# A change to a kernel

A Trainium2 kernel in Tile. Each change is traced through the code before it is run; then its result is given, and at the end why.

## The inputs

From the reference program:

~~~python
D_MODEL = 1024
BATCH = 1
SEQ = 2048
DEPTH = 2
DEC_BATCH = 8
DEC_SEQ = 16
PAST_LEN = 1024
CHUNK = 64
N_MIXERS = 2
N_S5 = (DEPTH + 1) // 2
N_GDN = DEPTH // 2
EPS = 1e-6
S5_WIDTH = D_MODEL
S5_GROUP = 16
S5_GROUPS = S5_WIDTH // S5_GROUP
S5_STATE = 64
GDN_DK = 128
GDN_DV = 128
GDN_QK_HEADS = D_MODEL // 256
GDN_V_HEADS = 2 * GDN_QK_HEADS
GDN_QK_WIDTH = GDN_QK_HEADS * GDN_DK
GDN_V_WIDTH = GDN_V_HEADS * GDN_DV
GDN_CONV = 4
GDN_CONV_CH = 2 * GDN_QK_WIDTH + GDN_V_WIDTH
GDN_IN = GDN_CONV_CH + GDN_V_WIDTH + 2 * GDN_V_HEADS
kernel_name = "s5_gdn_hybrid_stream_step"
F32 = jnp.float32
_drawn_inputs = setup_inputs
def setup_inputs(seed: int = 0) -> dict:
    key = jax.random.key(seed)
    ks = iter(jax.random.split(key, 40))
    def nrm(shape, s):
        return jax.random.normal(next(ks), shape, F32) * s
    def unif(shape, lo, hi):
        return jax.random.uniform(next(ks), shape, F32, minval=lo, maxval=hi)
    D, E, G, P = D_MODEL, S5_WIDTH, S5_GROUPS, S5_STATE
    lam_im = jnp.broadcast_to(jnp.pi * jnp.arange(P, dtype=F32), (N_S5, G, P))
    dt = jnp.exp(unif((N_GDN, GDN_V_HEADS), math.log(1e-3), math.log(1e-1)))
    return {
        "x_prompt": nrm((BATCH, SEQ, D), 1.0),
        "x_sample": nrm((DEC_BATCH, DEC_SEQ, D), 1.0),
        "c_prompt": nrm((BATCH, D), 1.0),
        "c_sample": nrm((DEC_BATCH, D), 1.0),
        "state_s5_re": nrm((N_S5, DEC_BATCH, G, P), 0.1),
        "state_s5_im": nrm((N_S5, DEC_BATCH, G, P), 0.1),
        "state_gdn": nrm((N_GDN, DEC_BATCH, GDN_V_HEADS, GDN_DK, GDN_DV), 0.1),
        "state_gdn_conv": nrm((N_GDN, DEC_BATCH, GDN_CONV - 1, GDN_CONV_CH), 1.0),
        "norm_g": 1.0 + nrm((DEPTH, D), 0.02),
        "w_ada": nrm((DEPTH, D, 3 * D), 0.5 * D ** -0.5),
        "b_ada": nrm((DEPTH, 3 * D), 0.02),
        "s5_w_in": nrm((N_S5, D, 2 * E), D ** -0.5),
        "s5_log_step": unif((N_S5, G), math.log(1e-3), math.log(1e-1)),
        "s5_lambda_re": -0.5 + nrm((N_S5, G, P), 0.01),
        "s5_lambda_im": lam_im + nrm((N_S5, G, P), 0.01),
        "s5_b_re": nrm((N_S5, G, P, S5_GROUP), (2 * S5_GROUP) ** -0.5),
        "s5_b_im": nrm((N_S5, G, P, S5_GROUP), (2 * S5_GROUP) ** -0.5),
        "s5_c_re": nrm((N_S5, G, S5_GROUP, P), 0.5),
        "s5_c_im": nrm((N_S5, G, S5_GROUP, P), 0.5),
        "s5_d": nrm((N_S5, E), 1.0),
        "s5_w_glu": nrm((N_S5, E, E), E ** -0.5),
        "s5_b_glu": nrm((N_S5, E), 0.02),
        "s5_w_out": nrm((N_S5, E, D), E ** -0.5),
        "gdn_w_in": nrm((N_GDN, D, GDN_IN), D ** -0.5),
        "gdn_conv_w": nrm((N_GDN, GDN_CONV, GDN_CONV_CH), 0.5),
        "gdn_a_log": jnp.log(unif((N_GDN, GDN_V_HEADS), 1.0, 16.0)),
        "gdn_dt_bias": dt + jnp.log(-jnp.expm1(-dt)),
        "gdn_norm_g": 1.0 + nrm((N_GDN, GDN_DV), 0.02),
        "gdn_w_out": nrm((N_GDN, GDN_V_WIDTH, D), GDN_V_WIDTH ** -0.5),
        "final_g": 1.0 + nrm((D,), 0.02),
    }
def setup_inputs(seed=0):
    import zlib
    import numpy as np
    out = dict(_drawn_inputs(seed))
    spreads = {}
    factors = {'s5_lambda_re': 10.687, 's5_b_glu': 57.365, 'gdn_norm_g': 28.315, 'final_g': 8.354}
    for name, (base, spread) in spreads.items():
        noise = np.random.default_rng([zlib.crc32(name.encode()), seed]).standard_normal(out[name].shape)
        drawn = base * np.exp(spread * noise) if base else spread * noise
        out[name] = __import__('jax').numpy.asarray(drawn.astype(out[name].dtype))
    for name, factor in factors.items():
        out[name] = (out[name] * factor).astype(out[name].dtype)
    return out
~~~

## The kernel

This version passes the check below. Parts that the changes do not touch are left out, as marked.

~~~python
import math
from contextlib import ExitStack
import numpy as np
import concourse.bass as bass
import concourse.tile as tile
from concourse import mybir
from concourse._compat import with_exitstack
from concourse.masks import make_identity
F32 = mybir.dt.float32
F32R = mybir.dt.float32r
I32 = mybir.dt.int32
AF = mybir.ActivationFunctionType
ALU = mybir.AluOpType
PSUM = bass.MemoryType.PSUM
DRAM = bass.MemoryType.DRAM
P = 128
# ... lines 17 to 34 left out
def bc(ap, axis, n):
    a = ap.unsqueeze(axis)
    shape = list(a.shape)
    shape[axis] = n
    return a.broadcast_to(shape)
# ... lines 40 to 42 left out
def kernel_body(ctx: ExitStack, tc: tile.TileContext, I, O, upto="Z"):
# ... lines 44 to 57 left out
    T, V, S, G, SY = (Engine(e) for e in (nc.tensor, nc.vector, nc.scalar, nc.gpsimd, nc.sync))
# ... lines 59 to 108 left out
    def load_w(hi, lo, src, raw, after=(), E=V):
# ... lines 110 to 136 left out
        V.tensor_scalar(p, r, cf[8], cf[7], op0=ALU.mult, op1=ALU.add)
# ... lines 138 to 141 left out
        V.tensor_scalar(ki, ki, 127, None, op0=ALU.add)
        V.tensor_scalar(ki, ki, 23, None, op0=ALU.logical_shift_left)
        V.scalar_tensor_tensor(out, p, 1.0, ki.bitcast(F32), op0=ALU.add, op1=ALU.mult)
    def ada_steps(gi, pool, pps, mpool, mtag):
        c0, acc = gi * 2048, []
        def step(k):
# ... lines 148 to 156 left out
            for j in range(4):
                T.matmul(ps[32 * j:32 * j + 32, :], lhsT=cs[:, k, :], rhs=wt[j],
                         start=(k == 0), stop=(k == KC - 1), tile_position=(0, 32 * j))
# ... lines 160 to 171 left out
        return [lambda k=k: step(k) for k in range(KC)] + [finish]
# ... lines 173 to 192 left out
    with ExitStack() as pa:
        xp = pa.enter_context(tc.tile_pool(reuse_waits="tile", name="xp", bufs=3))
        sst = pa.enter_context(tc.tile_pool(reuse_waits="tile", name="sst", bufs=1))
# ... lines 196 to 215 left out
        def norm_r(acc, r=None, fold=False):
            ps = psn.tile([P, NCH], F32, tag="ms", name="ms")
            if fold:
                V.tensor_add(acc[:, 0], acc[:, 0], acc[:, 1])
            for hf in range(1 if fold else 2):
                T.matmul(ps, lhsT=onesd, rhs=acc[:, hf], start=(hf == 0), stop=(fold or hf == 1))
# ... lines 222 to 228 left out
        def norm_x(xt, fold=False):
            return norm_mul(xt, norm_r(norm_sq(xt), fold=fold))
# ... lines 231 to 255 left out
        fold = sst.tile([P, 9], F32, name="fold")
        V.tensor_add(fold, ident[:, 0:9], ident[:, 32:41])
        V.tensor_add(fold, fold, ident[:, 64:73])
        V.tensor_add(fold, fold, ident[:, 96:105])
# ... lines 260 to 286 left out
        def first_mod(k, wt):
            for kc in range(KC):
                j = kc % 4
                T.matmul(psm[32 * j:32 * j + 32, 0:256], lhsT=cs[:, kc, :], rhs=wt[kc // 4][:, j].rearrange("p w n -> p (w n)"),
                         start=(kc < 4), stop=(kc >= 4), tile_position=(0, 32 * j))
# ... lines 292 to 294 left out
        def first_scale(k, mA):
            psc = psn.tile([P, 2, 16], F32, tag="ms", name=f"psc{k}")
            for w in range(2):
                T.matmul(psc[:, w, 0:9], lhsT=mA[:, w * P:w * P + P], rhs=fold, start=True, stop=True)
# ... lines 299 to 317 left out
        for hf in range(2):
            SY.dma_start(xcur[:, 4 * hf:4 * hf + 4], I["xT"][512 * hf:512 * hf + 512, 0:NCH].rearrange("(k p) n -> p k n", p=P))
        wt, raws = load_mod(0), [load_raw(0), load_raw(1)]
        T.ordered = V.ordered = S.ordered = True
# ... lines 322 to 364 left out
        after = [V.last]
        T.ordered = V.ordered = S.ordered = False
# ... lines 367 to 377 left out
        for j, (q0, add) in enumerate(((0.25, math.pi / 2), (0.0, 0.0))):
# ... lines 379 to 436 left out
        def s5_tables(part):
            prs = slice(part * 4, part * 4 + 4)
            sp = sst.tile([P, 2, SPW], F32, tag="sp", name=f"sp{part}")
            pw = sp[:, :, PWO:BBO].rearrange("p b (l r n) -> p r b l n", l=2, r=3)
            pi, pr = pw[:, 0], pw[:, 1]
            pt1 = sst.tile([P, 2, 2, 4], F32, tag="pt1", name="pt1")
            pt2 = sst.tile([P, 2, 2, 4], F32, tag="pt2", name="pt2")
            G.memset(pr[:, :, :, 0], 1.0)
            G.memset(pi[:, :, :, 0], 0.0)
            for h, d in ((0, pr), (1, pi)):
                G.tensor_copy(d[:, :, :, 1], abar[:, h, prs].rearrange("p (b l) -> p b l", b=2))
            n = 1
            while n < 8:
                cmul(pr[:, :, :, n + 1:2 * n + 1], pi[:, :, :, n + 1:2 * n + 1],
                     pr[:, :, :, 1:n + 1], pi[:, :, :, 1:n + 1],
                     pr[:, :, :, n:n + 1].broadcast_to([P, 2, 2, n]),
                     pi[:, :, :, n:n + 1].broadcast_to([P, 2, 2, n]),
                     pt1[:, :, :, 0:n], pt2[:, :, :, 0:n], E=G)
                n *= 2
            G.tensor_scalar(pw[:, 2], pi, -1.0, None, op0=ALU.mult)
            E = nc.gpsimd if part else SY
            bb = sst.tile([P, 2, 4, 16], F32, tag="bb", name=f"bb{part}")
            for i in range(2):
                E.dma_start(bb[:, i], I["bN"][:, i, prs])
                E.dma_start(sp[:, :, CCO + 32 * i:CCO + 32 * i + 32], I["cN"][:, i, prs].rearrange("p (b l) c -> p b (l c)", b=2))
            tb = sst.tile([P, 4, 16], F32, tag="tb", name="tb")
            tb2 = sst.tile([P, 4, 16], F32, tag="tb2", name="tb2")
            ov = sp[:, :, BBO:BDO].rearrange("p b (r l c) -> p r b l c", r=2, l=2)
            for r, (x, y, op) in enumerate(((0, 1, ALU.subtract), (1, 0, ALU.add))):
                G.tensor_mul(tb, bb[:, x], bc(nr[:, prs], 2, 16))
                G.tensor_mul(tb2, bb[:, y], bc(ni[:, prs], 2, 16))
                G.tensor_tensor(ov[:, r], tb.rearrange("p (b l) c -> p b l c", b=2),
                                tb2.rearrange("p (b l) c -> p b l c", b=2), op=op)
            G.memset(sp[:, :, BDO:CCO], 0.0)
            bv = sp[:, :, BBO:BDO].rearrange("p b (q c) -> p b q c", c=16)
            dv = sp[:, :, BDO:CCO].rearrange("p b (q g c) -> p b q g c", g=2, c=16)
            for g2 in range(2):
                ln = slice(64 * g2, 64 * g2 + 64)
                G.tensor_copy(dv[ln, :, :, g2], bv[ln])
            for i in range(2):
                nc.gpsimd.dma_start(sp_d[2 * part + i], sp[:, i])
        def rot_table(part):
            prs = slice(2 * part, 2 * part + 2)
            tw = rtp.tile([P, 2, 2, SEG], F32, tag="tw", name=f"tw{part}")
            q1 = rtp.tile([P, 2, 64], F32, tag="q1", name="q1")
            q2 = rtp.tile([P, 2, 64], F32, tag="q2", name="q2")
            V.tensor_copy(tw[:, :, :, 0], gk[:, :, 0, prs].rearrange("p r g -> p g r"))
            for lv in range(7):
                n = 1 << lv
                cmul(tw[:, :, 0, n:2 * n], tw[:, :, 1, n:2 * n], tw[:, :, 0, 0:n], tw[:, :, 1, 0:n],
                     bc(gk[:, 0, lv, prs], 2, n), bc(gk[:, 1, lv, prs], 2, n),
                     q1[:, :, 0:n], q2[:, :, 0:n], E=V)
            nc.scalar.dma_start(tw_d[part], tw)
        ada = ada_steps(1, wr, psa, sp1, "sq") + ada_steps(2, wr, psa, sp1, "sq")
        for j in range(8):
            hh, hl = hcur
            T.ordered = j == 1
            for cb in range(8):
                if cb == 4:
                    if j < 7:
                        hcur = apply_mod(j + 1, xnext) if j else hnext
                    V.ordered = S.ordered = j == 0
                    if j < 6:
                        xn, xl = load_x(j + 2)
                        if j == 0:
                            xnext = norm_x(xn)
                    V.ordered = S.ordered = False
                    s5_tables(j)
                    SY.ordered = False
                    with later(after):
                        for i in range(3 * j, min(3 * j + 3, 16)):
                            rot_table(i)
                if j > 0:
                    ps = psd4.tile([P, NCH], F32, tag="d", name=f"pd{j}_{cb}")
# ... lines 511 to 517 stand in the diff
        wz_hi, wz_lo = pairs(wp, "wz")
        for cb in range(8):
            with tc.issue_after(xl):
                load_w(wz_hi[cb], wz_lo[cb], col_block(I["w_in0"], 8 + cb),
                       wr.tile([P, KC, P], F32, tag="r", name=f"wr1_{cb}"))
    if upto == "A":
        return dict(u_d=u_d, h0_d=h0_d, sp_d=sp_d, tw_d=tw_d)
    zst = {"n": 0}
    hp = pab.enter_context(tc.tile_pool(reuse_waits="tile", name="hpz", bufs=3))
    def load_h0(j):
        hh, hl = [], []
        for hf in range(2):
            xt = xz.tile([P, 4, NCH], F32, tag="x", name=f"hz{j}_{hf}")
            nc.sync.dma_start(xt, h0_d[j][512 * hf:512 * hf + 512].rearrange("(k p) n -> p k n", p=P))
            a, b = split_x(f"z{j}", xt, hf)
            hh, hl = hh + a, hl + b
        return hh, hl
    def z_block():
        j, cb = divmod(zst["n"], 8)
        zst["n"] += 1
        if cb == 0:
            zst["cur"] = zst.pop("next")
        if cb == 2 and j < 7:
            zst["next"] = load_h0(j + 1)
        hh, hl = zst["cur"]
        ps = psd.tile([P, NCH], F32, tag="d", name=f"pdz{j}_{cb}")
        mm3(ps, ks(wz_hi[cb]), ks(wz_lo[cb]), hh, hl)
        o = ev.tile([P, NCH], F32, tag="o", name=f"evz{j}_{cb}")
        S.copy(o, ps)
        nc.scalar.dma_start(z_d[j][cb], o)
    with ExitStack() as pb:
        ps5 = pb.enter_context(ExitStack())
        b2 = ps5.enter_context(tc.tile_pool(reuse_waits="tile", name="b2", bufs=2))
        b1 = ps5.enter_context(tc.tile_pool(reuse_waits="tile", name="b1", bufs=1))
        b3 = ps5.enter_context(tc.tile_pool(reuse_waits="tile", name="b3", bufs=3))
        ps_t = pb.enter_context(tc.tile_pool(reuse_waits="tile", name="ps_t", bufs=1, space=PSUM))
        ps_b = pb.enter_context(tc.tile_pool(reuse_waits="tile", name="ps_b", bufs=1, space=PSUM))
        ps_y = pb.enter_context(tc.tile_pool(reuse_waits="tile", name="ps_y", bufs=2, space=PSUM))
        stN = b1.tile([P, 32, 2, 8], F32, name="stN")
        nc.sync.dma_start(stN, I["stN"])
        ax = b1.tile([P, 32, 2, 8], F32, name="ax")
        ar_, ai_ = bc(a8[:, 0], 2, 8), bc(a8[:, 1], 2, 8)
        def advance(dst, src):
            axt = b1.tile([P, 32, 8], F32, tag="abtt", name="axt")
            G.tensor_mul(dst[:, :, 0], src[:, :, 0], ar_)
            G.tensor_mul(axt, src[:, :, 1], ai_)
            G.tensor_sub(dst[:, :, 0], dst[:, :, 0], axt)
            G.tensor_mul(dst[:, :, 1], src[:, :, 0], ai_)
            G.tensor_mul(axt, src[:, :, 1], ar_)
            G.tensor_add(dst[:, :, 1], dst[:, :, 1], axt)
        advance(ax, stN)
        fsp = b1.tile([P, 32, 2], F32, name="fsp")
        bs = b1.tile([P, 32, 2, 8, 2], F32, name="bs")
        fe = b1.tile([P, 2, 32, 2], F32, name="fe")
        def s5_setup(b):
            sp = b3.tile([P, SPW], F32, tag="sp", bufs=2, name=f"sp_{b}")
            nc.sync.dma_start(sp, sp_d[b])
            pw = sp[:, PWO:BBO].rearrange("p (l r n) -> p l r n", l=2, r=3)
            bbv = sp[:, BBO:BDO].rearrange("p (r l c) -> p r l c", r=2, l=2)
            bdv = sp[:, BDO:CCO].rearrange("p (r l m) -> p r l m", r=2, l=2)
            ccv = sp[:, CCO:SPW].rearrange("p (r l c) -> p r l c", r=2, l=2)
            abt = b1.tile([P, 2, 2, 8, 16], F32, tag="abt", name=f"abt{b}")
            tt = b1.tile([P, 2, 2, 9, 16], F32, tag="tt", name=f"abtt{b}")
            for l in range(2):
                V.tensor_mul(abt[:, l], bc(bc(bbv[:, 0, l], 1, 8), 1, 2), bc(pw[:, l, 0:2, 0:8], 3, 16))
                V.tensor_mul(tt[:, l, :, 0:8], bc(bc(bbv[:, 1, l], 1, 8), 1, 2), bc(pw[:, l, 1:3, 0:8], 3, 16))
            V.tensor_add(abt.rearrange("p l r n c -> p (l r) (n c)"), abt.rearrange("p l r n c -> p (l r) (n c)"),
                         tt.rearrange("p l r n c -> p (l r) (n c)")[:, :, 0:128])
            ab = b2.tile([P, 4, P], F32, tag="ab", name=f"ab{b}")
            pt = ps_t.tile([P, 4, P], F32, tag="t", name=f"abT{b}")
            for q in range(4):
                T.transpose(pt[:, q, :], abt[:, q // 2, q % 2].rearrange("p n c -> p (n c)"), ident)
            S.copy(ab, pt)
            ca = b3.tile([P, 2, 2, 9, 16], F32, tag="ca", bufs=2, name=f"ca{b}")
# ... lines 592 to 600 left out
            for l in range(2):
                for r in range(2):
                    T.matmul(pk[32 * l:32 * l + 32, :], lhsT=bdv[:, r, l],
                             rhs=ca[:, l, r, 0:8, :].rearrange("p n c -> p (n c)"), start=(r == 0), stop=(r == 1),
                             tile_position=(0, 32 * l))
# ... lines 606 to 621 left out
        def s5_main(b, u, tw, ca, ab, toe):
            prs = slice(2 * b, 2 * b + 2)
# ... lines 624 to 631 left out
            for pl in range(2):
                pb_ = ps_b.tile([P, 2, 512], F32, tag="b", name=f"pb{b}_{pl}")
                for ri in range(2):
                    for g2 in range(2):
                        T.matmul(pb_[64 * g2:64 * g2 + 64, ri, 0:NCH], lhsT=ab[:, 2 * pl + 1 - ri, 64 * g2:64 * g2 + 64],
                                 rhs=u[:, 2 * pl + g2], start=True, stop=True, tile_position=(0, 64 * g2))
# ... lines 638 to 669 left out
            for pl in range(2):
# ... lines 671 to 674 left out
                for r in range(2):
                    for wi, xi in ((0, 0), (0, 1), (1, 0)):
                        for i in range(2):
                            ln = slice(64 * i, 64 * i + 64)
                            i_ = T.matmul(pys[i], lhsT=ca[wi][ln, pl, r], rhs=xs[xi][ln, pl, r],
                                          start=False, stop=(r == 1 and wi == 1), tile_position=(64 * i, 0))
# ... lines 681 to 687 left out
        par = s5_setup(0)
        ld = s5_load(0)
        for b in range(16):
            nxt = (s5_load(b + 1), s5_setup(b + 1)) if b < 15 else None
            ends = s5_main(b, *ld, *par)
            if nxt:
                ld, par = nxt
# ... lines 695 to 715 left out
    with ExitStack() as px:
# ... lines 717 to 720 left out
        py = px.enter_context(ExitStack())
# ... lines 722 to 727 left out
        def rpool(es, nm, bufs):
            return es.enter_context(tc.tile_pool(reuse_waits="tile", name=nm, bufs=bufs, side="right"))
# ... lines 730 to 735 left out
        CG = (slice(0, 128), slice(128, 224), slice(224, NCH))
# ... lines 737 to 741 left out
        def split_h(h, s0, sn, src, E):
            for g in range(3):
                hv, lv = (slots(t, g)[:, s0:s0 + sn] for t in h)
                S.copy(hv, src[:, :, CG[g]])
                E.tensor_sub(lv, src[:, :, CG[g]], hv.bitcast(F32))
        def load_h(k, E=V):
            rows = slice(k * P, (k + 1) * P)
            parts = []
            if k in (1, 4):
                for s0, sn in ((2, 2), (4, 2), (6, 2), (1, 1)) if k == 1 else ((2, 3), (5, 3), (1, 1)):
                    if sn < 3:
                        xk = d3.tile([P, 2, NCH], F32, tag="ac", name=f"xk{k}_{s0}")[:, 0:sn]
                    else:
                        xk = wst.tile([P, 3, NCH], F32, tag="wh" if s0 == 2 else "wl", name=f"xk{k}_{s0}")
                    nc.sync.dma_start(xk, h_d[1][rows] if s0 == 1 else h_d[0][rows, s0 - 2:s0 - 2 + sn])
                    parts.append((s0, sn, xk))
            else:
# ... lines 759 to 762 left out
                nc.sync.dma_start(xk[:, 1:7], h_d[0][rows])
                nc.sync.dma_start(xk[:, 0:1], h_d[1][rows])
                parts.append((1, 7, xk))
            def split(h):
                for s0, sn, src in parts:
                    split_h(h, s0, sn, src, E)
            return split
        def c_load(j, after=()):
# ... lines 771 to 802 left out
        for j in range(8):
# ... lines 804 to 828 left out
            else:
                py.close()
                pc.close()
                cst2 = ctx.enter_context(tc.tile_pool(reuse_waits="tile", name="cst2", bufs=1, side="right"))
                sc = {n: cst2.tile([P, 17, 8], F32, name="sc_" + n) for n in ("cb", "nc2", "ku", "beta", "egl", "eg")}
                egls = cst2.tile([P, 8, 8], F32, name="egls")
# ... lines 835 to 888 left out
            for ob in range(8):
# ... lines 890 to 892 left out
                if ob % 4 == 3:
                    o4 = slice(ob - 3, ob + 1)
# ... lines 895 to 902 left out
    def epool(nm, bufs, **kw):
        return pe.enter_context(tc.tile_pool(reuse_waits="tile", name=nm, bufs=bufs, **kw))
    def epar(n):
        return eb if n % 2 else ea0
    def epx(n):
        return eb1 if n % 2 else ea0
    def h4(ap, hf):
        return ap[:, 4 * hf:4 * hf + 4]
    def load_x(n, t, loads_only=False):
        smp = t == 16
        kq = (eb1 if n == 1 else ea0).tile([P, 8, P], F32, tag="kq", name=f"ekq{t}")
        SY.dma_start(kq, kq_d[t])
        ra = None if smp else (eb1 if n % 2 else e1).tile([P, 8, P], F32, tag="ra", name=f"era{t}")
# ... lines 916 to 955 left out
    def k_turn(p, E=G):
        n, t, kq, kh = (p[i] for i in ("n", "t", "kq", "kh"))
        p["kup"] = kup = epar(n).tile([P, 8, P], F32, tag="kup", name=f"kup{t}")
        pk = pse.tile([P, 4, P], F32, tag="e", name=f"epk{t}")
        for h in range(4):
            T.transpose(pk[:, h, :], kq[:, h, :], ident)
        V.tensor_mul(kup.rearrange("p (h r) i -> p h r i", r=2), bc(pk, 2, 2),
                     bc(sc["ku"][:, t].rearrange("p (h r) -> p h r", r=2), 3, P))
        if kh is not None:
            p["kl"] = kl = eb1.tile([P, 8, P], F32R, tag="kq", name=f"ekl{t}")
            E.tensor_sub(kl, kq, kh.bitcast(F32))
    def k_prod(p):
        t, kq, kh, ra, rb = (p[i] for i in ("t", "kq", "kh", "ra", "rb"))
        pg = [pse.tile([P, 2, 2, P], F32, tag="e", name=f"epg{t}_{hf}") for hf in range(2)]
        for w in range(4):
            s = slice(w, w + 5, 4)
            mmk(pg[w // 2][:, w % 2], p, w, *((kq[:, s], None) if kh is None else (p["kl"][:, s], kh[:, s])))
        for w_, r_ in ((0, ra), (1, rb)):
            for hf in range(2) if r_ is not None else ():
                rv = h4(r_, hf).rearrange("p (h r) i -> p h r i", r=2)
# ... lines 976 to 979 left out
    def v_turn(p):
        n, t, vt = p["n"], p["t"], p["vt"]
        p["bv"] = bv = epar(n).tile([P, 8, P], F32, tag="bv", name=f"bv{t}")
        for hf in range(2):
            pv = pse.tile([P, 4, P], F32, tag="e", name=f"epv{t}_{hf}")
            for h in range(4):
                T.transpose(pv[:, h, :], vt[:, 4 * hf + h, :], ident)
            V.tensor_mul(h4(bv, hf), pv, bc(sc["beta"][:, t, 4 * hf:4 * hf + 4], 2, P))
            yield
    def invert(p):
        t, ra, x, y = (p[i] for i in ("t", "ra", "x", "y"))
        pq = pse.tile([P, 8, 32], F32, tag="e", name=f"epq{t}")
        for h in range(8):
            for b in (0, 2):
                r0, r1 = slice(32 * b, 32 * b + 32), slice(32 * b + 32, 32 * b + 64)
                T.matmul(pq[r1, h, :], lhsT=ra[r0, h, r1], rhs=y[r0, h, 0:32], start=True, stop=True,
                         tile_position=(32 * b, 32 * b + 32))
        qt = eb1.tile([P, 8, 32], F32, tag="qt", name=f"qt{t}")
# ... lines 998 to 1000 left out
        px_ = pse.tile([P, 8, 32], F32, tag="e", name=f"epx{t}")
        for h in range(8):
            for b in (0, 2):
                r0, r1 = slice(32 * b, 32 * b + 32), slice(32 * b + 32, 32 * b + 64)
                T.matmul(px_[r0, h, :], lhsT=qt[r1, h, :], rhs=x[r1, h, r1], start=True, stop=True,
                         tile_position=(32 * b + 32, 32 * b))
            T.matmul(px_[32:64, h, :], lhsT=x[32:64, h, 32:64], rhs=qt[32:64, h, :], start=True, stop=True,
                     tile_position=(32, 32))
# ... lines 1009 to 1012 left out
        halves = (slice(0, 64), slice(64, 128))
        pq = pse.tile([P, 4, 64], F32, tag="e", name=f"epq2{t}")
        for h in range(8):
            T.matmul(pq[halves[h % 2], h // 2, :], lhsT=ra[0:64, h, 64:128], rhs=y[0:64, h, :], start=True, stop=True,
                     tile_position=(0, 64 * (h % 2)))
        qt2 = eb1.tile([P, 8, 64], F32, tag="qt", name=f"qt2{t}")
        S.copy(qt2[64:128, 0::2], pq[0:64])
        V.tensor_copy(qt2[64:128, 1::2], pq[64:128])
        yield
        px_ = pse.tile([P, 4, 64], F32, tag="e", name=f"epx2{t}")
        for h in range(8):
            T.matmul(px_[halves[h % 2], h // 2, :], lhsT=qt2[64:128, h, :], rhs=x[64:128, h, 64:128],
                     start=True, stop=True, tile_position=(64, 64 * (h % 2)))
        S.mul(x[0:64, 0::2, 64:128], px_[0:64], -1.0)
        V.tensor_scalar(x[0:64, 1::2, 64:128], px_[64:128], -1.0, None, op0=ALU.mult)
        yield
    def ohl(w_, i, dt, nm):
        return ((eb if w_ else eb1) if i % 2 else ea1).tile([P, 8, P], dt, tag=("ohi", "olo")[w_], name=nm)
    def rsqrt(out, ss, n, w, nm):
        ms = es.tile([P, 8], F32, tag="nms", name=f"nms{nm}")[:, 0:w]
        tt = es.tile([P, 8], F32, tag="ntt", name=f"ntt{nm}")[:, 0:w]
        S.activation(tt, ss, AF.Ln, scale=1.0 / n, bias=epst)
        S.activation(out, tt, AF.Exp, scale=-0.5)
        V.tensor_scalar(ms, ss, 1.0 / n, EPS, op0=ALU.mult, op1=ALU.add)
        V.tensor_mul(tt, out, out)
        V.tensor_mul(tt, tt, ms)
        V.tensor_scalar(tt, tt, -0.5, 1.5, op0=ALU.mult, op1=ALU.add)
        V.tensor_mul(out, out, tt)
    def load_z(t):
        zt = e1.tile([P, 8, P], F32, tag="zt", name=f"ezt{t}")
        SY.dma_start(zt, zz_d[t])
        return zt
    def gate(t, oo, ssq, zt=None):
        zt = zt or load_z(t)
        rs = es.tile([P, 8], F32, tag="rs", name=f"rs{t}")
        rsqrt(rs, ssq, P, 8, f"h{t}")
        for hf in range(2):
            V.tensor_mul(h4(oo, hf), h4(oo, hf), bc(rs[:, 4 * hf:4 * hf + 4], 2, P))
        def split(between=lambda: None):
            hi = ohl(0, t + 1, F32R, f"ohi{t}")
            lo = ohl(1, t + 1, F32R, f"olo{t}")
            obs = []
            for hf in range(2):
                pT = psh.tile([P, 4, P], F32, tag="h", name=f"poT{t}_{hf}")
                for i in range(4):
                    T.transpose(pT[:, i], oo[:, 4 * hf + i], ident)
                ob = e2.tile([P, 4, P], F32, tag="ob", name=f"ob{t}_{hf}")
                V.scalar_tensor_tensor(ob, pT, ngd, h4(zt, hf), op0=ALU.mult, op1=ALU.mult)
                obs.append(ob)
            between()
            for hf, ob in enumerate(obs):
                S.copy(h4(hi, hf), ob)
                (V if t > 14 else G).tensor_sub(h4(lo, hf), ob, h4(hi, hf).bitcast(F32))
            return hi, lo
        return split
    def sample(p, between):
        n, t, kq, kup, bv, x, pt_ = (p[i] for i in ("n", "t", "kq", "kup", "bv", "x", "rb"))
        ssq = es.tile([P, 8], F32, tag="ssq", name=f"ssq{t}")
        oo = epar(n).tile([P, 8, P], F32, tag="vo", name=f"oo{t}")
        nck = es.tile([P, 2, 8], F32, name="nck")
        egk = es.tile([P, 2, 8], F32, name="egk")
        V.tensor_mul(nck, bc(sc["nc2"][:, t], 1, 2), bc(par, 2, 8))
        V.tensor_mul(egk, bc(sc["eg"][:, t], 1, 2), bc(par, 2, 8))
        def first(h):
            pool, tg = ((wsr, "wr"), (eb1, "ohi"), (ea1, "ohi"), (ea1, "olo"))[h % 4]
            s0 = pool.tile([P, 8, P], F32, tag=tg, name=f"s0_{h}")
            SY.dma_start(s0, I["S0"][:, h].rearrange("q k v -> k q v"))
            p1 = pse.tile([P, 2, 2, P], F32, tag="e", name=f"sp1{h}")
            for w_ in range(2):
                for a in range(4):
                    T.matmul(p1[32 * a:32 * a + 32, w_], lhsT=kq[:, h // 2 + 4 * w_, 32 * a:32 * a + 32],
                             rhs=s0[:, 2 * a:2 * a + 2, :], start=True, stop=True, tile_position=(0, 32 * a))
            r = es.tile([P, P], F32, tag="sqe", name=f"sr{h}")
            V.scalar_tensor_tensor(r, p1[:, 0, 0], nck[:, 0, h:h + 1], bv[:, h], op0=ALU.mult, op1=ALU.add)
            V.scalar_tensor_tensor(r, p1[:, 0, 1], nck[:, 1, h:h + 1], r, op0=ALU.mult, op1=ALU.add)
            S.activation(oo[:, h], p1[:, 1, 0], AF.Copy, scale=egk[:, 0, h:h + 1])
# ... lines 1089 to 1110 stand in the diff
            nxa = first(h + 1) if h < 7 else None
            second(h, *a)
            a = nxa
            between(h)
        return lambda zt: gate(t, oo, ssq, zt)
    def below(m, val, strict, blk):
        G.affine_select(out=m, in_=m, compare_op=ALU.is_gt if strict else ALU.is_ge, fill=val, base=0,
                        pattern=[[1, P]], channel_multiplier=-1)
        if blk:
            m3 = m.rearrange("p (a b) -> p a b", b=16)
            G.affine_select(out=m3, in_=m3, compare_op=ALU.is_ge, fill=val, base=0,
                            pattern=[[-16, 8], [0, 16]], channel_multiplier=1)
    G.memset(maskB, 0.0)
    below(maskB, NEG, False, False)
    G.memset(maskBs, 0.0)
    below(maskBs, NEG, False, True)
    G.memset(maskA, 0.0)
    below(maskA, NEG, True, False)
    with pd:
        hpb = rpool(pd, "hpb", 1)
        ph1 = pd.enter_context(ExitStack())
        hpb1 = rpool(ph1, "hpb1", 1)
        hh_ += h_tiles((hpb1, hpb, hpb), range(3, KC), (0, 2, 1))
        def hcols(n0, n, s0=0):
            g = sum(8 * q.stop <= n0 for q in CG)
            c = slice(n0 // 8 - CG[g].start, (n0 + n) // 8 - CG[g].start)
            return [[slots(h[i], g)[:, s0:, c] for h in hh_] for i in range(2)]
        def by_token(ps, n):
            return ps.rearrange("p (s c) -> p c s", c=n // 8)
        psmp.__exit__(None, None, None)
        pd1 = pd.enter_context(ExitStack())
        psd1 = pd1.enter_context(tc.tile_pool(reuse_waits="tile", name="psd1", bufs=5, space=PSUM))
        pss = pd1.enter_context(tc.tile_pool(reuse_waits="tile", name="pss", bufs=3, space=PSUM))
        first = [psd1.tile([P, 512], F32, tag="d", name=f"pc0_{n0}") for n0, n in NATT]
        def first_block(k):
            for i in (0, 3, 4, 1, 2):
                n0, n = NATT[i]
                h, l = (t[k] for t in hcols(n0, n, 1))
                ps = first[i][:, 0:7 * n // 8]
                T.matmul(ps, lhsT=wnext[0][:, k], rhs=h, start=(k == 0), stop=False)
                T.matmul(ps, lhsT=wnext[0][:, k], rhs=l, start=False, stop=False)
                T.matmul(ps, lhsT=wnext[1][:, k], rhs=h, start=False, stop=(k == KC - 1))
        lds = [load_h(3), load_h(4), load_h(5), load_h(6)]
        T.ordered = True
        first_block(0)
        norm(pss.tile([P, 512], F32, tag="s", name="msc")[:, 0:NCH])
        first_block(1)
        first_block(2)
        for k in range(3, KC):
            lds[k - 3](hh_[k])
            if k == 3:
                lds.append(load_h(7))
            first_block(k)
        V.tensor_mul(xs, xs, bc(r[:, NPC:NCH].rearrange("p (q h) -> p q h", h=2), 1, 8))
        V.tensor_mul(xs, xs, bc(gs1[:, :, 1:9], 3, 2))
        V.tensor_add(xs, xs, bc(dsh, 3, 2))
        h0 = [xa_pool.tile([P, KC, NCH], F32R, tag=t, name=t + "_0") for t in ("gh", "gl")]
        first0 = pss.tile([P, 512], F32, tag="s", name="pc0_s")[:, 0:NCH]
        for k in range(KC):
            sh, xi = modT[:, 24 + k, 0:1], xa[:, k]
            V.scalar_tensor_tensor(xi[:, 0:NPC], r[:, 0:NPC], gs1[:, k, 0:1], xi[:, 0:NPC], op0=ALU.mult, op1=ALU.mult)
            S.activation(h0[0][:, k], xi, AF.Identity, bias=sh)
            V.scalar_tensor_tensor(h0[1][:, k], xi, sh, h0[0][:, k].bitcast(F32), op0=ALU.add, op1=ALU.subtract)
        mm3(first0, ks(wnext[0]), ks(wnext[1]), ks(h0[0]), ks(h0[1]))
        T.ordered = False
        for g in range(3):
            for k in range(KC):
                hv, lv = (slots(t, g)[:, 0] for t in hh_[k])
                S.copy(hv, h0[0][:, k, CG[g]].bitcast(F32))
                G.tensor_copy(lv, h0[1][:, k, CG[g]].bitcast(F32))
        xap.__exit__(None, None, None)
        d1 = rpool(pd1, "d1", 1)
        convw = d1.tile([P, 16, 4], F32, name="convw")
        nc.sync.dma_start(convw, I["convw"])
# ... lines 1185 to 1195 left out
        def conv_block(b, w, hooks={}):
# ... lines 1197 to 1246 left out
            def sums(after):
                pr = pss.tile([P, 512], F32, tag="s", name=f"pr{b}")
                pl = pss.tile([P, 4], F32, tag="s", name=f"prl{b}")
                with tc.issue_after(after):
                    for tt in range(4):
                        T.matmul(pr[32 * tt:32 * tt + 32, :], lhsT=one1, rhs=sqf[:, tt * 512:(tt + 1) * 512],
                                 start=True, stop=True, tile_position=(0, 32 * tt))
# ... lines 1254 to 1264 left out
        with ExitStack() as pq:
            sqp = pq.enter_context(tc.tile_pool(reuse_waits="tile", name="sqp", bufs=1, side="right"))
            xq = pq.enter_context(tc.tile_pool(reuse_waits="tile", name="xq", bufs=1, side="right"))
            def x1_order(k, hf):
                cs_ = slice(136 * hf, 136 * hf + 136)
                xk = xq.tile([P, 8, 136], F32, tag="xk", bufs=2, name=f"x1k{k}_{hf}")
                nc.sync.dma_start(xk, x1_d[k * P:(k + 1) * P, :, cs_])
                def turn(i):
                    xn = xq.tile([P, 272], F32, tag="xn", bufs=3, name=f"x1n{k}_{hf}_{i}")
                    S.copy(xn.rearrange("p (c s) -> p s c", s=8), xk[:, :, 34 * i:34 * i + 34])
                    c0 = 1088 * hf + 272 * i
                    nc.scalar.dma_start(x1n_d[k * P:(k + 1) * P, c0:c0 + 272], xn)
# ... lines 1277 to 1323 left out
        with ExitStack() as pq:
# ... lines 1325 to 1334 left out
            G.affine_select(out=blv, in_=blv, compare_op=ALU.is_ge, fill=0.0, base=0,
                            pattern=[[-16, 8], [0, 16]], channel_multiplier=1)
            G.affine_select(out=blv, in_=blv, compare_op=ALU.is_ge, fill=0.0, base=15,
                            pattern=[[16, 8], [0, 16]], channel_multiplier=-1)
# ... lines 1339 to 1397 left out
            rows = arr("rows", 2)
            V.tensor_add(rows[:, 0], gcum, lnb)
            V.tensor_add(rows[:, 0], rows[:, 0], lk)
            V.tensor_add(rows[:, 1], gcum, lq)
            ex, eo = a4, b4
            V.tensor_copy(ex[:, 0], lnb)
            V.tensor_copy(ex[:, 1], rows[:, 0])
# ... lines 1405 to 1412 left out
            dexp([t_[:, 0:136] for t_ in tmp], sc["eg"].rearrange("p t h -> p (t h)"),
                 rows[:, 1].rearrange("p t h -> p (t h)"))
            dexp([t_[:, 0:64] for t_ in tmp], egls.rearrange("p a b -> p (a b)"),
                 gc[:, 2].rearrange("p t h -> p (t h)")[:, 0:64])
            for w_ in range(2):
                rf = rows[:, w_].rearrange("p t h -> p (t h)")
# ... lines 1419 to 1440 left out
        for b in range(4):
            rs, cs_ = slice(32 * b, 32 * b + 32), slice(32 * b, 32 * b + 32)
            G.tensor_copy(m32[rs, 0], maskA[rs, cs_])
            G.tensor_copy(m32[rs, 1], mAs[rs, cs_])
        def diag_blocks(qd, ts):
# ... lines 1446 to 1461 left out
            def products(i, t, after):
                kt = kts[i]
                with tc.issue_after(after):
                    for h in range(4):
                        for b in range(4):
                            T.matmul(pt[32 * b:32 * b + 32, i, h, :], lhsT=kt[:, h, 32 * b:32 * b + 32],
                                     rhs=kt[:, h, 32 * b:32 * b + 32], start=True, stop=True,
                                     tile_position=(0, 32 * b))
            return ra, rf, pt, {i + 1: [lambda after, i=i, t=t: products(i, t, after)] for i, t in enumerate(ts)}
        def lane_solve(qd, ts, ra, rf, pt):
            n = len(ts)
            ln = 32 * n
            rv = rf.rearrange("p (h r) i -> p h r i", r=2)
            V.tensor_mul(rv, rv, bc(pt[:, 0:n].rearrange("p t h i -> p (t h) i"), 2, 2))
            for i in range(n):
                nc.scalar.dma_start(dram_ap(nd_d[qd][i], 0, [[32, P], [4096, 8], [1, 32]]), ra[:, i])
            nn = lp.tile([P, 32, 32], F32, tag="nn", name=f"nn{qd}")
            xx = lp.tile([P, 32, 32], F32, tag="xx", name=f"xx{qd}")
            tp = lp.tile([P, 256], F32, tag="tp", name=f"tp{qd}")
            nc.sync.dma_start(nn[0:ln].rearrange("p a b -> p (a b)"), nd_d[qd].rearrange("t l n -> (t l) n"))
            G.memset(xx, 0.0)
            G.memset(xx.rearrange("p a b -> p (a b)")[:, 0:1024:33], 1.0)
            for k in range(31, 0, -1):
                m = 32 - k
                tv = tp[0:ln, 0:k * m].rearrange("p (a b) -> p a b", a=k)
                V.tensor_mul(tv, bc(nn[0:ln, 0:k, k], 2, m), bc(xx[0:ln, k, k:32], 1, k))
                V.tensor_sub(xx[0:ln, 0:k, k:32], xx[0:ln, 0:k, k:32], tv)
            nc.sync.dma_start(xd_d[qd].rearrange("t l n -> (t l) n"), xx[0:ln].rearrange("p a b -> p (a b)"))
            if qd == 4:
                return
            S.copy(nn[0:ln], xx[0:ln].rearrange("p a b -> p b a"))
            nc.sync.dma_start(yd_d[qd].rearrange("t l n -> (t l) n"), nn[0:ln].rearrange("p a b -> p (a b)"))
        solve = {9: 0, 10: 4, 11: 1, 13: 2, 15: 3}
        for b in range(9, 16):
            w = wnext
            wnext = load_blk((b + 1) * P)
            if b not in solve:
                conv_block(b, w)
                continue
            qd = solve[b]
            ts = range(4 * qd, min(4 * qd + 4, 17))
            *dg, hooks = diag_blocks(qd, ts)
            conv_block(b, w, hooks)
            lane_solve(qd, ts, *dg)
        pl_.close()
        nc.sync.dma_start(O["ho"], hout)
        for b in range(16, 21):
            w = wnext
            wnext = load_blk((b + 1) * P)
            for n0, n in NATT:
                gate_cols(b, w, n0, n, psd1, "d")
        pd1.close()
        ea0 = epool("ea0", 1)
        pso, psh, pse = (epool(nm, n, space=PSUM) for nm, n in (("pso", 2), ("psh", 4), ("pse", 2)))
        xf = [ea0.tile([P, 8, P], F32, name="xf0")]
        G.memset(xf[0], 0.0)
        for hf in range(2):
            pt = psh.tile([P, 512], F32, tag="h", name=f"pg9{hf}")
            for i in range(4):
                T.transpose(pt[0:9, i * P:(i + 1) * P], modT[:, 40 + 4 * hf + i, :], ident)
            g9 = d3.tile([P, 512], F32, tag="ac", name=f"g9{hf}")
            S.copy(g9[0:9], pt[0:9])
            nc.sync.dma_start(g1_d[:, 512 * hf:512 * hf + 512], g9[0:9])
        p16 = load_x(0, 16)
        k_prod(p16)
        k_turn(p16)
        load_v(p16)
        list(v_turn(p16))
        wz = {21: wnext}
        t_ = pbp.tile([P, 2, KC, P], F32R, tag="pb", name="wd23")
        wz[22] = load_blk(22 * P, dst=(t_[:, 0], t_[:, 1]))
        wz[23] = load_blk(23 * P)
        for b, w in wz.items():
            for n0, n in NATT[0:2]:
                gate_cols(b, w, n0, n, pso, "o")
        ph1.close()
        ea1, es, eb1 = epool("ea1", 1), epool("es", 2), epool("eb1", 1)
        ngd = es.tile([P, 1], F32, name="ngd")
# ... lines 1540 to 1550 stand in the diff
            G.memset(z_, 0.0)
        rest = [(b, w, n0, n) for n0, n in NATT[2:] for b, w in wz.items()]
        p0 = {}
        def between(h=8):
            with later([p0["ex"]] if p0 else []):
                i_ = gate_cols(*rest.pop(0), pso, "o")
            if h == 3:
                with later([i_]):
                    p0.update(load_x(1, 0))
                    k_prod(p0)
            if h == 5:
                list(invert(p0))
            return i_
        sample_gate = sample(p16, between)
        while rest:
            last_silu = between()
    if upto == "D":
        return dict(kq_d=kq_d, v_d=v_d, zz_d=zz_d, row_d=row_d, x1n_d=x1n_d, nd_d=nd_d, xd_d=xd_d, yd_d=yd_d)
    if True:
        eb, e1 = epool("eb", 1), epool("ee1", 1)
        ex, e2 = epool("eex", 2), epool("ee2", 2)
        with tc.issue_after(last_silu):
            S.preload_act_table_set("natural_log_exp_and_others")
        w2_raw, w2_hi, w2_lo = [], [None] * KC, []
        w2_hi[0:4] = [e1.tile([P, D], F32R, name=f"w2h{k}") for k in range(4)]
        w2_raw.append(e1.tile([P, D], F32R, tag="w2r0", name="w2l0"))
        w2_raw += [e1.tile([P, D], F32, tag=f"w2r{k + 1}" if k < KC - 1 else "x1", name=f"w2r{k}") for k in range(KC)]
        w2_hi[4:8] = [e1.tile([P, D], F32R, name=f"w2h{k}") for k in range(4, KC)]
        state = {}
        def ks_prod(p):
            t, bv = p["t"], p["bv"]
            sh, sl = state["S"]
            for hf in range(2):
                p1 = psh.tile([P, 4, P], F32, tag="h", name=f"pks{t}_{hf}")
                for i in range(2):
                    s = 2 * hf + i
                    mmk(p1[:, 2 * i:2 * i + 2], p, s, sl[:, 2 * s:2 * s + 2, :], sh[:, 2 * s:2 * s + 2, :])
                for i in range(4):
                    h = 4 * hf + i
                    V.scalar_tensor_tensor(bv[:, h], p1[:, i], sc["nc2"][:, t, h:h + 1], bv[:, h],
                                           op0=ALU.mult, op1=ALU.add)
        def qs_prod(p):
            t, oo = p["t"], p["oo"]
            sh, sl = state["S"]
            for hf in range(2):
                pq = psh.tile([P, 4, P], F32, tag="h", name=f"pqs{t}_{hf}")
                for i in range(2):
                    s = 2 * hf + i
                    mmk(pq[:, 2 * i:2 * i + 2], p, 4 + s, sl[:, 2 * s:2 * s + 2, :], sh[:, 2 * s:2 * s + 2, :])
                for i in range(4):
                    h = 4 * hf + i
                    S.activation(oo[:, h], pq[:, i], AF.Copy, scale=sc["eg"][:, t, h:h + 1])
                yield
        def new_values(p):
            t, x, bv = p["t"], p["x"], p["bv"]
            p["vn"] = []
            for hf in range(2):
                p2 = psh.tile([P, 4, P], F32, tag="h", name=f"pvn{t}_{hf}")
                for i in range(4):
                    T.matmul(p2[:, i], lhsT=x[:, 4 * hf + i, :], rhs=bv[:, 4 * hf + i], start=True, stop=True)
                vn = e2.tile([P, 4, P], F32, tag="vn", name=f"vn{t}_{hf}")
                S.copy(vn, p2)
                p["vn"].append(vn)
        def new_state(p):
            t, kup = p["t"], p["kup"]
            nh = ea1.tile([P, 8, P], F32R, tag="S", name=f"Sh{t}")
            nl = eb1.tile([P, 8, P], F32R, tag="S", name=f"Sl{t}")
            for hf in range(2):
                p3 = psh.tile([P, 4, P], F32, tag="h", name=f"psu{t}_{hf}")
                for i in range(4):
                    T.matmul(p3[:, i], lhsT=kup[:, 4 * hf + i, :], rhs=p["vn"][hf][:, i], start=True, stop=True)
                if t == 0:
                    V.tensor_copy(h4(Sf, hf), p3)
                else:
# ... lines 1625 to 1628 left out
                if t < 15:
                    S.copy(h4(nh, hf), h4(Sf, hf))
                    G.tensor_sub(h4(nl, hf), h4(Sf, hf), h4(nh, hf).bitcast(F32))
            state["S"] = nh, nl
        def outputs(p):
            t, oo = p["t"], p["oo"]
            ssq = es.tile([P, 8], F32, tag="ssq", name=f"ssq{t}")
            for hf in range(2):
                p4 = psh.tile([P, 4, P], F32, tag="h", name=f"poc{t}_{hf}")
                for i in range(4):
                    T.matmul(p4[:, i], lhsT=p["rb"][:, 4 * hf + i, :], rhs=p["vn"][hf][:, i], start=True, stop=True)
                if t == 0:
                    V.tensor_copy(h4(oo, hf), p4)
                else:
                    V.tensor_add(h4(oo, hf), h4(oo, hf), p4)
                for i in range(4):
                    S.activation(p4[:, i], oo[:, 4 * hf + i], AF.Square,
                                 accum_out=ssq[:, 4 * hf + i:4 * hf + i + 1])
            return t, oo, ssq
        def project(t, hi, lo):
# ... lines 1649 to 1656 left out
            cols = [slice(hf * 512, hf * 512 + 512) for hf in range(2)]
# ... lines 1658 to 1663 left out
            def residual(hf, ps):
                xh = xo[:, cols[hf]]
                V.tensor_mul(xh, ps, gr[:, cols[hf]])
                px = psh.tile([P, 512], F32, tag="h", name=f"epx1{t}_{hf}")
# ... lines 1668 to 1706 left out
        V.ordered = True
# ... lines 1708 to 1829 left out
    I = {k: nc.dram_tensor("in_" + k, v.shape, F32, kind="ExternalInput").ap() for k, v in arrays.items()}
# ... lines 1831 to 1837 left out
    nc, _ = _build(arrays)
    r = run_bass_kernel_spmd(nc, [{"in_" + k: v for k, v in arrays.items()}], core_ids=[0])
    return _unlay({k: r.results[0]["out_" + k] for k in _OSHAPE})
~~~

## The check

Each version is built for the chip and then run in the instruction-level simulator with its race detector on. The run must end, and the outputs must be finite and agree with the reference within bounds. A version can fail by a data race, a semaphore race, a deadlock, NaN or inf, wrong values, a read of memory that it has not written, or a refusal by the build. The simulator fills memory that was never written with NaN and refuses most reads of bytes that still belong to an earlier tile. Tile gives a tile its slot at its first write; tiles of one tag take their slots in the order in which the code first writes them, while other ready work may be reordered; a deadlock over slots is found when the kernel is built.

## Change 1, to the kernel above

~~~diff
--- before.py
+++ after.py
@@ -511,7 +511,7 @@
                     i_ = mm3(ps, ks(wu_hi[cb]), ks(wu_lo[cb]), hh, hl)
                     store_u(j, cb, ps)
                 if cb == 7 and 0 < j < 6:
-                    xnext = norm_x(xn)
+                    xnext = norm_x(xn, fold=True)
                 if j > 1 and cb % 3 == 1:
                     with later([xl, i_]):
                         ada.pop(0)()
@@ -1089,22 +1089,22 @@
             V.scalar_tensor_tensor(oo[:, h], p1[:, 1, 1], egk[:, 1, h:h + 1], oo[:, h], op0=ALU.mult, op1=ALU.add)
             return s0, r
         def second(h, s0, r):
-            p2 = psh.tile([P, 2, P], F32, tag="h", name=f"sp2{h}")
+            p2 = pse.tile([P, 2, P], F32, tag="e", name=f"sp2{h}")
             T.matmul(p2[:, 0], lhsT=x[:, h, :], rhs=r, start=True, stop=True)
             vn = es.tile([P, P], F32, tag="sr", name=f"svn{h}")
             S.copy(vn, p2[:, 0])
             T.matmul(p2[:, 1], lhsT=pt_[:, h, :], rhs=vn, start=True, stop=True)
             V.tensor_add(oo[:, h], oo[:, h], p2[:, 1])
             S.activation(p2[:, 1], oo[:, h], AF.Square, accum_out=ssq[:, h:h + 1])
-            vm = (eb1 if h % 2 else ea1).tile([P, 8, P], F32, tag="S", name=f"vm{h}")
-            V.tensor_mul(vm, bc(vn, 1, 8), bc(seq, 2, P))
-            for hf in range(2):
-                p4 = psh.tile([P, 4, P], F32, tag="h", name=f"sp4{h}_{hf}")
-                T.matmul(p4, lhsT=kup[:, h], rhs=h4(vm, hf), start=True, stop=True)
-                for qq in range(4):
-                    q = 4 * hf + qq
-                    V.scalar_tensor_tensor(s0[:, q], s0[:, q], egls[:, q, h:h + 1], p4[:, qq],
-                                           op0=ALU.mult, op1=ALU.add)
+            vm = (eb1 if h % 2 else ea1).tile([P, 2, P], F32, tag="S", name=f"vm{h}")
+            V.tensor_mul(vm, bc(vn, 1, 2), bc(par, 2, P))
+            p4 = [psh.tile([P, 2, P], F32, tag="h", name=f"sp4{h}_{a}") for a in range(4)]
+            for a in range(4):
+                rows = slice(32 * a, 32 * a + 32)
+                T.matmul(p4[a], lhsT=kup[rows, h], rhs=vm[rows], start=True, stop=True, tile_position=(32 * a, 0))
+            for q in range(8):
+                V.scalar_tensor_tensor(s0[:, q], s0[:, q], egls[:, q, h:h + 1], p4[q // 2][:, q % 2],
+                                       op0=ALU.mult, op1=ALU.add)
             nc.gpsimd.dma_start(O["gdns"][:, h].rearrange("q k v -> k q v"), s0)
         a = first(0)
         for h in range(8):
@@ -1540,11 +1540,6 @@
         nc.sync.dma_start(ngd, I["ngd"])
         par = es.tile([P, 2], F32, name="par")
         V.tensor_reduce(par, ident.rearrange("p (a q b) -> p q a b", q=2, b=16), axis=mybir.AxisListType.XY, op=ALU.add)
-        seq = es.tile([P, 8], F32, name="seq")
-        G.memset(seq, 1.0)
-        for base, step, m in ((0, -16, 1), (15, 16, -1)):
-            G.affine_select(out=seq, in_=seq, compare_op=ALU.is_ge, fill=0.0, base=base,
-                            pattern=[[step, 8]], channel_multiplier=m)
         xf.append(eb1.tile([P, 8, P], F32, name="xf1"))
         y64 = {1: eb1.tile([P, 8, 64], F32, name="y641")}
         for z_ in (xf[1], y64[1]):
~~~

### Trace

1. The hunks, in order.
- Hunk 1: `norm_x(xn)` becomes `norm_x(xn, fold=True)` for j = 1..5. It touches `acc` and PSUM tag "ms".
- Hunk 2a: `p2` moves from `psh`/"h" (4 slots) to `pse`/"e" (2 slots), shape [P,2,P] unchanged.
- Hunk 2b: `vm` shrinks from [P,8,P] to [P,2,P] and is masked by `par` instead of `seq`. `p4` becomes four [P,2,P] tiles of "h", written by four K=32 row-tiled matmuls. The `s0` update reads `p4[q // 2][:, q % 2]`.
- Hunk 3: `seq`, its memset and two `affine_select` on GpSimd are removed.

2. Hunk 1. Does folding give the same mean square?
- The unfolded form accumulates `onesd.T @ acc[:,0]` and `onesd.T @ acc[:,1]` in `ps`.
- The folded form runs `V.tensor_add(acc[:, 0], acc[:, 0], acc[:, 1])`, then `range(1)`: hf = 0, `start=True`, `stop=(fold or ...)` = True.
- By linearity both give `onesd.T @ (acc0 + acc1)`, up to fp32 rounding. The group is opened and closed by one matmul.
- Both inputs of the add are SBUF slices of one tile, so they start on the same partition. The output overlaps input 0 exactly.
- `norm_x` passes `fold` through: `norm_r(norm_sq(xt), fold=fold)`.
- `norm_sq`, the dtype of `acc` and lines 222 to 228 are left out, so a later reader of `acc[:, 0]` is not visible.
- The add is traced at cb == 7, after `V.ordered = S.ordered = False` was set at cb == 4, so it sits outside the ordered window. Its read-after-write on `acc` is a tile dependency.

3. Hunk 2b, the mask. What does `par` hold?
- `ident.rearrange("p (a q b) -> p q a b", q=2, b=16)` splits column c as 32a + 16q + b, and the XY add reduces over a and b.
- So `par[p, q] = 1` when (p // 16) % 2 == q. For p = 5 it is (1,0), for p = 20 (0,1), for p = 37 (1,0), for p = 127 (0,1).
- The old mask: the first select keeps p − 16q ≥ 0 and the second keeps 15 + 16q − p ≥ 0, so `seq[p,q] = 1` when p // 16 == q.
- `par` is written by `V.tensor_reduce` in the context lines of hunk 3, which the diff keeps, and before `sample(p16, between)` is called.
- `bc(vn, 1, 2)` takes [P,P] to [P,1,P] to [P,2,P]. `bc(par, 2, P)` takes [P,2] to [P,2,1] to [P,2,P]. Both match `vm`, and all 256 columns are written on all 128 partitions.

4. Hunk 2b, the product. Is each sequence's update unchanged?
- Old: out[k, q, v] = Σ over tokens p with p // 16 == q of kup[p,h,k]·vn[p,v].
- New: `p4[a][k, j, v]` = Σ over p in 32a..32a+31 of kup[p,h,k]·vn[p,v]·par[p,j].
- a = 0: j = 0 keeps tokens 0..15 (sequence 0), j = 1 keeps 16..31 (sequence 1).
- a = 2: tokens 64..79 (sequence 4) and 80..95 (sequence 5).
- a = 3: tokens 96..111 (sequence 6) and 112..127 (sequence 7).
- Hence `p4[a][:, j]` is sequence 2a + j. The reader takes q = 0 → `p4[0][:,0]`, q = 5 → `p4[2][:,1]`, q = 7 → `p4[3][:,1]`, which is the same mapping. `egls[:, q, h:h + 1]` and `s0[:, q]` keep their indices.

5. Operand legality of the new matmul.
- `kup[rows, h]` is [32,128] in SBUF: K = 32, M = 128. `vm[rows]` is [32,2,128]: N = 256. The output is 128 partitions × 256 fp32 = 1 KiB, inside one 2 KiB bank.
- The Trainium skill, "TensorE: Matmul & The Clock Gate", requires the row position to equal the start partition of both operands and the column position to equal the output's start partition, at 0/32/64/96. Here both operands start at 32a = 0, 32, 64, 96, the output starts at 0, and `tile_position=(32 * a, 0)` matches.
- That page's remark on a quadrant-3 hardware bug stands in the list of column groups. The new matmul's column position is 0, and the same page measures four row tiles at 0, 32, 64 and 96.
- The `scalar_tensor_tensor` has one PSUM tensor input and runs on VectorE, which is allowed.

6. Do row tiles collide in a bank? The Trainium skill, "PSUM — Partial Sum Buffer", says different row tiles must not write one bank at the same time.
- The line `p4 = [psh.tile(...) for a in range(4)]` gives each row tile its own tile, each padded to a bank. `psh` has 4 slots, so the four live tiles sit in four banks.
- Across heads, head h+1's `p4[a]` takes a slot only after the release of its previous holder. The release depends on that holder's matmul and its two VectorE reads, so the earlier write to that bank has completed.
- Every matmul has `start=True` and owns its bank, so no `first_mm` clears the bits of another open group.
- TensorE writing `p4[a+1]` while VectorE reads `p4[a]` involves two different banks.

7. Can tag "h" deadlock with four tiles per head?
- `p2` has left "h", so `second(h)` needs exactly 4 of 4 slots.
- The earlier holders `pg90` and `pg91` are released after `S.copy(g9[0:9], pt[0:9])`, which depends on nothing in `sample`.
- `p4[a]` is released after the reads q = 2a and 2a+1. These need only `s0`, `egls` and `p4[a]` itself, never a later "h" tile.
- `between` passes `pso` to `gate_cols`, and the printed parts of `k_prod` and `invert` use `pse`, so they take nothing from "h".

8. Can tag "e" (2 slots) deadlock with `p2` added? The write order is sp1_0, sp1_1, sp2_0, sp1_2, sp2_1, sp1_3, and so on.
- sp2_0 needs one of sp1_0, sp1_1 released. The readers of `p1` are the three `scalar_tensor_tensor` and one `activation` inside `first`, and none needs `p2`. `r` and `oo` are in SBUF.
- sp1_2 needs sp1_1 or sp2_0 released, and sp1_1 is free by the same argument.
- `r` (tag "sqe", 2 slots): sr2 needs sr0 released, which is sp2_0's first matmul. That matmul precedes sp1_2 in the "e" order, so there is no cycle.
- After `second(3)`: `pg` takes both slots and needs sp1_4 and sp2_3 released. sp1_4's readers write sr4, which needs sr2 released by sp2_2's matmul, already earlier. sp2_3's last access is the Square activation, which depends only on earlier code.
- sp1_5 follows and needs one `pg` tile released. Its readers are in `k_prod`, at lines 976 to 979, left out, and are traced before `first(5)`.
- After `second(5)`, `invert` allocates its four tiles one after another, each read by code that precedes the next write.
- Last trip: sp1_7 is written before sp2_6, then sp2_7, with no further `first`.
- `s0_4` in "wr" needs `s0_0` released by its store, which waits on head 0's `p4` and not on any later "e" tile.

9. Accesses within `p2` keep their sequence: matmul, ScalarE copy, matmul, VectorE add, ScalarE write, all on one tile, and Tile orders different engines on the same bank. PSUM space does not grow: each tile pads to one bank, and 2 + 4 + 2 = 8 banks. Tag "S" is sized to its largest tile, so `Sh`/`Sl` at [P,8,P] keep it at 4 KiB per partition.

10. Hunk 3. Apart from the removed instructions themselves, the only printed reader of `seq` was the replaced multiply. The three removed GpSimd instructions wrote only `seq`, and VectorE's wait for `seq` goes with them. The neighbouring memsets of `xf[1]` and `y64[1]` carry their own tile dependencies. SBUF use shrinks.

11. Weighing. No printed line shows a fault. The arithmetic of both rewrites matches the old form, and both PSUM tags have a release order without a cycle. The riskiest new access is the set of four row-tiled writes, closed by the line that allocates one `psh` tile per `a` from four slots. The residual risks, in order, are a build refusal of the row tile at 96 or of the folded add, then a slot cycle through the omitted lines of `k_prod`. The version is expected to pass.

Verdict before the run: it passes the check (chance of passing: 86 in 100).

### Result

The version passed the check. It also gave the right result on a Trainium2 chip.

## Why change 1 passed

A near version failed with a data race:

~~~text
PsumBankConflict: PSUM bank conflict (core 0): PE WRITE(sp40_0_18912) and the earlier PE WRITE(sp40_0_18912) both use PSUM bank 3, partitions 0-31, and nothing orders them: the earlier instruction is PE instruction #10206 and engine PE is only synchronized with PE instructions through #10198. PSUM collision: two Tensor Engine matmuls from different row tiles (stationary operands at SBUF partitions 0 and 32, tiling mode 32x128) write the same PSUM bank quadrant (partitions 0-127 and 0-127) without ordering. The PE array runs different row tiles of one tiling mode concurrently; on trn2 this is NRT error 1004 (PSUM_COLLISION) at 4 or more fp32 columns per matmul and silently wrong sums at 1-2 c [cut]
~~~

From that version to this one:

~~~diff
--- before.py
+++ after.py
@@ -1090,5 +1090,5 @@
             return s0, r
         def second(h, s0, r):
-            p2 = psh.tile([P, 2, P], F32, tag="h", name=f"sp2{h}")
+            p2 = pse.tile([P, 2, P], F32, tag="e", name=f"sp2{h}")
             T.matmul(p2[:, 0], lhsT=x[:, h, :], rhs=r, start=True, stop=True)
             vn = es.tile([P, P], F32, tag="sr", name=f"svn{h}")
@@ -1099,11 +1099,10 @@
             vm = (eb1 if h % 2 else ea1).tile([P, 2, P], F32, tag="S", name=f"vm{h}")
             V.tensor_mul(vm, bc(vn, 1, 2), bc(par, 2, P))
-            p4 = [psh.tile([P, 4, P], F32, tag="h", name=f"sp4{h}_{hf}") for hf in range(2)]
-            for a in (0, 2, 1, 3):
+            p4 = [psh.tile([P, 2, P], F32, tag="h", name=f"sp4{h}_{a}") for a in range(4)]
+            for a in range(4):
                 rows = slice(32 * a, 32 * a + 32)
-                T.matmul(p4[a // 2][:, 2 * (a % 2):2 * (a % 2) + 2], lhsT=kup[rows, h], rhs=vm[rows], start=True, stop=True,
-                         tile_position=(32 * a, 0))
-            for q in (0, 1, 4, 5, 2, 3, 6, 7):
-                V.scalar_tensor_tensor(s0[:, q], s0[:, q], egls[:, q, h:h + 1], p4[q // 4][:, q % 4],
+                T.matmul(p4[a], lhsT=kup[rows, h], rhs=vm[rows], start=True, stop=True, tile_position=(32 * a, 0))
+            for q in range(8):
+                V.scalar_tensor_tensor(s0[:, q], s0[:, q], egls[:, q, h:h + 1], p4[q // 2][:, q % 2],
                                        op0=ALU.mult, op1=ALU.add)
             nc.gpsimd.dma_start(O["gdns"][:, h].rearrange("q k v -> k q v"), s0)
~~~

The place most open to a break is the state update in `second`, where four K=32 matmuls run with `tile_position=(32 * a, 0)` and each writes all 128 output partitions. The deciding rule is in the message and in the Trainium skill, "PSUM — Partial Sum Buffer": two TensorE writes from different row tiles of one tiling mode must not hit one bank quadrant unordered, and issue order does not keep them apart.

The near version allocated two [P,4,P] tiles, 2 KiB each, one bank. `p4[a // 2]` sent a = 0 and a = 1 into the first tile. The message names that pair: `sp40_0`, stationary operands at partitions 0 and 32, bank 3. The order `(0, 2, 1, 3)` only placed another matmul between them, and disjoint columns did not help. By the same indexing a = 2 and a = 3 share the second tile; the message does not reach them.

This version holds through `p4 = [psh.tile([P, 2, P], F32, tag="h", ...) for a in range(4)]`: one tile, hence one bank, per row tile. These four fill all 4 slots of `psh`, and `p2` now sits in `pse`. Before the change each matmul into `p4` contracted over all 128 partitions, so no row tiles existed there. The near version on a chip: not run.

The trace in hindsight. Step 6 decided it: one `psh` tile per `a`, four live tiles in four banks, which is exactly what the near version lacked. Step 2 rested on the left-out `norm_sq` and tail of `norm_r`. Step 7 rested on the left-out bodies of `gate_cols` and `mmk` and part of `invert`. Step 8 rested on the left-out readers of `pg` in `k_prod` and of the first tiles in `invert`. The result settles the doubts of step 11: the build accepted the row tile at 96 and the folded add, and found no slot cycle in tag "e" or "h". The chip run also gave the right result.

To carry over. When a full-height matmul is split into row tiles with `tile_position=(32 * a, 0)`, check that each row tile writes its own PSUM tile, since disjoint columns or a shuffled issue order do not separate them. Then count the live tiles of that tag against its slots.
